# A change to a kernel

A Trainium2 kernel in Tile for eight cores. Each change is traced through the code before it is run; then its result is given, and at the end why.

## The inputs

From the reference program:

~~~python
D_MODEL = 1024
BATCH = 1
SEQ = 1024
DEPTH = 2
GRID_W = 64
CTX_LEN = 256
D_MIX = D_MODEL
D_RET = D_MIX // 2
D_RWKV = D_MIX - D_RET
HEAD_DIM = 64
N_RET_HEADS = D_RET // HEAD_DIM
N_RWKV_HEADS = D_RWKV // HEAD_DIM
RET_CHUNK = 128
LORA_W = 64
LORA_A = 64
SHIFT_K = 3
D_SHIFT = 3 * D_RWKV + LORA_W + LORA_A
D_IN = 4 * D_RET + D_SHIFT + D_RWKV
ROPE_BASE = 10000.0
NORM_EPS = 1e-6
RWKV_GN_EPS = 64e-5
IN_SPLITS = [D_RET, 2 * D_RET, 3 * D_RET, 4 * D_RET, 4 * D_RET + D_SHIFT]
RWKV_SPLITS = [D_RWKV, 2 * D_RWKV, 3 * D_RWKV, 3 * D_RWKV + LORA_W]
kernel_name = 'hymba_retention_rwkv7_prefix_dit'
~~~

The reference program's inputs, by name, type and shape, before any split over the cores:

~~~text
x: bfloat16 [1, 1024, 1024]
c: bfloat16 [1, 1024]
ctx: bfloat16 [1, 256, 1024]
c_ctx: bfloat16 [1024]
norm_w: bfloat16 [2, 1024]
w_mod: bfloat16 [2, 1024, 3072]
b_mod: bfloat16 [2, 3072]
w_in: bfloat16 [2, 1024, 4224]
ret_log_gamma: bfloat16 [2, 2, 8]
ret_norm_w: bfloat16 [2, 512]
rwkv_shift_w: bfloat16 [2, 3, 1664]
rwkv_w0: bfloat16 [2, 2, 512]
rwkv_w2: bfloat16 [2, 2, 64, 512]
rwkv_a0: bfloat16 [2, 2, 512]
rwkv_a2: bfloat16 [2, 2, 64, 512]
rwkv_k_k: bfloat16 [2, 512]
rwkv_k_a: bfloat16 [2, 512]
rwkv_r_k: bfloat16 [2, 8, 64]
rwkv_ln_w: bfloat16 [2, 512]
rwkv_ln_b: bfloat16 [2, 512]
w_out: bfloat16 [2, 1024, 1024]
final_norm_w: bfloat16 [1024]
~~~

## The kernel

This version passes the check below. Parts that the changes do not touch are left out, as marked.

~~~python
import math
import ml_dtypes
import numpy as np
import concourse.bass as bass
from concourse import mybir
from concourse.kernels.custom_comms.mesh import (
    tile_mesh_allgather_device,
    tile_mesh_alltoall_device,
)
from concourse.libnrt import PhysicalAddress
from concourse.replica_groups import get_dma_mask_from_physical, logical_to_physical_core_id
BF = mybir.dt.bfloat16
F32 = mybir.dt.float32
ACT = mybir.ActivationFunctionType
OP = mybir.AluOpType
ALL = ("core_a", "core_b", "hbm")
GROUPS = [list(range(8))]
L = 2
NCH = 20
DECAY = -0.5 * math.exp(-0.5)
def input_shard_spec():
    return {
# ... lines 23 to 38 left out
def _constants():
# ... lines 40 to 59 left out
    def two(f, b=None):
        return np.concatenate([f, f if b is None else b], 0).astype(np.float64)
    cols["mxn"] = -two(lo & b16)
    cols["mxt"] = -two(up & b16)
# ... lines 64 to 75 left out
    for k, v in cols.items():
        off[k] = (p, p + v.shape[1])
        p += v.shape[1]
        parts.append(v)
    cst = np.concatenate(parts, 1).astype(ml_dtypes.bfloat16)
# ... lines 81 to 92 left out
    for k, v in f.items():
        foff[k] = (p, p + v.shape[1])
        p += v.shape[1]
        fparts.append(v)
    fc = np.concatenate(fparts, 1).astype(ml_dtypes.bfloat16)
# ... lines 98 to 104 left out
def kernel(tc, ins, outs):
# ... lines 106 to 115 left out
    ) as pa, tc.psum_pool(name="pb", bufs=2) as pb, tc.psum_pool(name="pz", bufs=2) as pz:
        def A(dt=F32):
            return pa.tile([128, 512 if dt == F32 else 1024], dt, name="A", tag="A")
        def B(dt=F32):
            return pb.tile([128, 512 if dt == F32 else 1024], dt, name="B", tag="B")
        def Zt():
            return pz.tile([128, 512], F32, name="Z", tag="Z")
        mm = nc.tensor.matmul
        V, S, G = nc.vector, nc.scalar, nc.gpsimd
        load = {"a": 0.0, "v": 0.0}
        box = {}
        def cost(e, n):
            load[e] += 60 + 1.04 * n if e == "v" else 80 + 0.83 * n
        def evac(o, i, n=512, e=None):
            if e is None:
                e = "a" if load["a"] <= load["v"] else "v"
            cost(e, n)
            if e == "a":
                return S.copy(o, i)
            return V.tensor_copy(o, i)
        def sync_after(a, b):
            tc.add_manual_dep(a.ins, b.ins.name, mybir.DependencyInfo(mybir.DependencyClass.Sync, mybir.DependencyReason.DATA), reason="order")
        def after(a, b):
            tc.add_manual_dep(a.ins, b.ins.name, mybir.DependencyInfo(mybir.DependencyClass.NoSync, mybir.DependencyReason.DATA), reason="order")
        cst = cp.tile([128, cst_np.shape[1]], BF, name="cst")
        r0t = cp.tile([30, 128], BF, name="r0t")
        rows = cp.tile([36, 128], BF, name="rows")
        crow = cp.tile([16, 128], BF, name="crow")
        wm = cp.tile([128, L, 8, 384], BF, name="wm", tag="wo")
        xs = cp.tile([128, 1024], BF, name="xs", tag="xs")
        cs_ = cp.tile([32, 1024], BF, name="cs_", tag="cs_")
        SD, GD, AD = nc.sync.dma_start, nc.gpsimd.dma_start, nc.scalar.dma_start
# ... lines 148 to 159 left out
        def load_wi(l, js, dep=None):
            if wi[l] is None:
                wi[l] = cp.tile([128, 8, 640], BF, name=f"wi{l}", tag="wi")
# ... lines 163 to 172 left out
        def load_wo(l, dep=None):
            wo[l] = cp.tile([128, 8, 1024], BF, name=f"wo{l}", tag="wo")
            for h in range(2):
                x = SD(out=wo[l][64 * h : 64 * h + 64],
                   in_=ins["w_out"][l, 512 * h : 512 * h + 512, :].rearrange("(r p) n -> p r n", p=64))
                if dep is not None:
                    sync_after(x, dep)
        V.memset(rows[:], 0.0)
        sw = ins["rwkv_shift_w"]
        def both(v, src):
            GD(out=rows[2 * v : 2 * v + 2, :].rearrange("p (d f) -> p d f", d=2),
               in_=src.unsqueeze(1).to_broadcast([2, 2, 64]))
        w2 = cp.tile([65, L, 128], BF, name="w2")
        xb = cp.tile([128, L, 128], BF, name="xb")
        lgb = cp.tile([128, 4], BF, name="lgb")
# ... lines 188 to 206 left out
        def C(k, p0=0, p1=128):
            return cst[p0:p1, CO[k][0] : CO[k][1]]
        ident = C("id")
        def const(v, name):
            t = cp.tile([128, 1], F32, name=name)
            V.memset(t[:], v)
            return t
        eps6 = const(1e-6, "eps6")
        epsm = const(1e-6, "epsm")
        V.memset(epsm[64:128], 64e-5)
        b10 = const(10.0 * math.log(2.0), "b10")
        one1 = cp.tile([128, 128], BF, name="one1")
        V.memset(one1[:], 1.0 / 1024)
        cth = cp.tile([16, 128], F32, name="cth")
        csl = cp.tile([16, 128], BF, name="csl")
        S.activation(cth[:], crow[:], ACT.Tanh, scale=0.5)
        ch_ = cp.tile([16, 128], F32, name="ch_")
        V.tensor_scalar(ch_[:], cth[:], 0.5, 0.5, OP.mult, OP.add)
        V.tensor_tensor(csl[:], ch_[:], crow[:], OP.mult)
        pst = B(BF)
        nc.tensor.transpose(pst[:, 0:16], csl[:], ident[0:16, 0:16])
        cT = cp.tile([128, 16], BF, name="cT")
        V.tensor_copy(cT[:], pst[:, 0:16])
        pst2 = B(BF)
        nc.tensor.transpose(pst2[:, 0:30], r0t[:], ident[0:30, 0:30])
        vec0 = cp.tile([128, 30], F32, name="vec0")
        V.tensor_copy(vec0[:], pst2[:, 0:30])
        md, scl, shb = [None] * L, [None] * L, [None] * L
        def adaln(l):
            mds = cp.tile([128, 3, 2], F32, name=f"mds{l}")
            pm = B()
            for m in range(3):
                for k in range(8):
                    mm(pm[:, 2 * m : 2 * m + 2], lhsT=wm[:, l, k, m * 128 : m * 128 + 128], rhs=cT[:, k::8],
                       start=(k == 0), stop=(k == 7))
            box["mds"] = V.tensor_tensor(mds[:], pm[:, 0:6].rearrange("p (m d) -> p m d", d=2),
                            vec0[:, 3 * l : 3 * l + 3].unsqueeze(2).to_broadcast([128, 3, 2]), OP.add)
            m = cp.tile([128, 8, 6], F32, name=f"md{l}")
            tile_mesh_allgather_device(
                tc, m[:], mds[:].rearrange("p m d -> p (m d)"), "R p f -> S p R f", replica_groups=GROUPS
            )
            md[l] = m[:].rearrange("p r (m d) -> p (r m) d", m=3)
            scl[l] = cp.tile([128, 8, 2], F32, name=f"scl{l}")
            V.scalar_tensor_tensor(scl[l][:], md[l][:, 8:16, :], 1.0,
                                   vec0[:, 6 + 8 * l : 14 + 8 * l].unsqueeze(2).to_broadcast([128, 8, 2]),
                                   OP.add, OP.mult)
            shb[l] = cp.tile([128, 8, 2], BF, name=f"shb{l}")
            V.tensor_copy(shb[l][:], md[l][:, 0:8, :])
        adaln(0)
        xT = cp.tile([128, 8, 160], F32, name="xT")
        hsC = cp.tile([128, 8, 32], BF, name="hsC")
        hsA = cp.tile([128, 8, 64], BF, name="hsA")
        hsB = cp.tile([128, 8, 64], BF, name="hsB")
        hC = cp.tile([128, 8, 8, 32], BF, name="hC")
        hA = cp.tile([128, 8, 8, 64], BF, name="hA")
        hB = cp.tile([128, 8, 8, 64], BF, name="hB")
        rsx = cp.tile([128, 160], F32, name="rsx")
        b3 = cp.tile([128, 2], F32, name="b3")
        hx = cp.tile([128, 160], BF, name="hx")
        W = 1283
        xP = wp.tile([128, W], BF, name="xP")
        def new_u():
            box["u"] = wp.tile([128, 8, 160], F32, name="u", tag="KR")
            box["sqx"] = wp.tile([128, 8, 160], BF, name="sqx", tag="qk")
        new_u()
        for h in range(4):
            p = A(BF)
            for k in range(2):
                kt = 2 * h + k
                nc.tensor.transpose(p[:, k * 160 : k * 160 + 32], cs_[:, kt * 128 : kt * 128 + 128], ident[0:32, 0:32])
                nc.tensor.transpose(p[:, k * 160 + 32 : k * 160 + 160], xs[:, kt * 128 : kt * 128 + 128], ident)
            pv = p[:, 0:320].rearrange("p (a b) -> p a b", a=2)
            V.tensor_copy(xT[:, 2 * h : 2 * h + 2, :], pv)
            S.activation(box["sqx"][:, 2 * h : 2 * h + 2, :], xT[:, 2 * h : 2 * h + 2, :], ACT.Square)
        def lnexp():
            return S.preload_act_table_set("natural_log_exp_and_others")
        def warm(n, rhs):
            p = Zt()
            for _ in range(n):
                mm(p[:], lhsT=one1[:], rhs=rhs, start=True, stop=True)
        def norm_x(t0):
            p = B()
            for k in range(8):
                mm(p[:, t0:160], lhsT=one1[:], rhs=box["sqx"][:, k, t0:160], start=(k == 0), stop=(k == 7))
            S.activation(rsx[:, t0:160], p[:, t0:160], ACT.Ln, bias=eps6[:])
            S.activation(rsx[:, t0:160], rsx[:, t0:160], ACT.Exp, scale=-0.5)
        def gathers(*triples):
            with tc.collective(replica_groups=GROUPS, shared_outs=[o for o, _, _ in triples], sems=len(triples)) as cc:
                incs = [cc.remote_dma_broadcast_einops(o, i, remote_sem=sem, repeat=pat)
                        for (o, i, pat), sem in zip(triples, cc.sems)]
                for (o, _, _), inc, sem in zip(triples, incs, cc.sems):
                    cc.wait_inc(sem, inc, acquire=[o])
        def scale_u(l, j):
            S.mul(box["u"][:, j, 32:160], xT[:, j, 32:160], scl[l][:, j, 0:1])
            G.tensor_scalar(box["u"][:, j, 0:32], xT[:, j, 0:32], scl[l][:, j, 1:2], None, OP.mult)
        def norm_h(l):
            norm_x(0)
            if l == 0:
                x = V.tensor_tensor(box["u"][:], xT[:], rsx[:].unsqueeze(1).to_broadcast([128, 8, 160]), OP.mult)
                after(x, box["mds"])
            def mul(dst, a, b):
                if l == 0:
                    d = 1 if a == 0 else 0
                    return V.tensor_tensor(dst[:], box["u"][:, :, a:b], scl[l][:, :, d : d + 1].to_broadcast([128, 8, b - a]), OP.mult)
                return V.tensor_tensor(dst[:], box["u"][:, :, a:b], rsx[:, a:b].unsqueeze(1).to_broadcast([128, 8, b - a]), OP.mult)
            warm(6, box["sqx"][:].rearrange("p a b -> p (a b)")[:, 0:512])
            mul(hsC, 0, 32)
            mul(hsA, 32, 96)
            x = mul(hsB, 96, 160)
            p, pb3 = B(), A()
            for src, c0, n in ((hsC, 0, 32), (hsA, 32, 64), (hsB, 96, 64)):
                for k in range(8):
                    mm(p[:, c0 : c0 + n], lhsT=wi[l][:, k, 384:512], rhs=src[:, k, :], start=(k == 0), stop=(k == 7))
            for k in range(8):
                mm(pb3[:, 0:2], lhsT=wi[l][:, k, 384:512], rhs=shb[l][:, k, :], start=(k == 0), stop=(k == 7))
            V.tensor_copy(b3[:], pb3[:, 0:2])
            V.tensor_scalar(hx[:, 0:32], p[:, 0:32], b3[:, 1:2], None, OP.add)
            V.tensor_scalar(hx[:, 32:160], p[:, 32:160], b3[:, 0:1], None, OP.add)
            gathers(
                (hC[:], hsC[:], "R p k f -> S p R k f"),
                (xP[:, 1:257].rearrange("p (r f) -> p r f", r=8), hx[:, 0:32], "R p f -> S p R f"),
                (xP[:, 258:1282].rearrange("p (r f) -> p r f", r=8), hx[:, 32:160], "R p f -> S p R f"),
                (hA[:], hsA[:], "R p k f -> S p R k f"),
                (hB[:], hsB[:], "R p k f -> S p R k f"),
            )
            warm(10, hsB[:].rearrange("p k f -> p (k f)"))
            return x
        pl0 = lnexp()
        last_h = norm_h(0)
        first_h = last_h
        late = []
        fc = cp.tile([128, fc_np.shape[1]], BF, name="fc")
        late.append(SD(out=fc[:], in_=d_fc[:]))
        rope = cp.tile([128, 2, 1024], BF, name="rope")
        late.append(SD(out=rope[:], in_=d_rope[:]))
        late.append(SD(out=wm[:, 1], in_=ins["w_mod"][1, :, :].rearrange("(k p) n -> p k n", p=128)))
        def FC(k, p0=0, p1=128):
            return fc[p0:p1, FO[k][0] : FO[k][1]]
        dummy = cp.tile([128, 1], BF, name="dummy")
        gate_op = G.tensor_copy(dummy[:], hsB[:, 7, 63:64])
        rkP = wp.tile([128, W], BF, name="rkP")
        vP = wp.tile([128, W], BF, name="vP")
        addT = wp.tile([128, 1280], BF, name="addT")
        gate = wp.tile([128, 1280], BF, name="gate")
        txw = wp.tile([65, 1280], BF, name="txw")
        XTE = wp.tile([128, NCH, 80], BF, name="XTE")
        X2F = wp.tile([128, NCH, 80], BF, name="X2F")
        O1 = wp.tile([128, NCH, 64], BF, name="O1")
        O2 = wp.tile([128, NCH, 64], BF, name="O2")
        Y1 = wp.tile([128, NCH, 64], BF, name="Y1")
        ZN = wp.tile([128, NCH, 64], BF, name="ZN")
        mixT = wp.tile([128, 8, 160], BF, name="mixT")
        got = wp.tile([128, 8, 160], BF, name="got")
# ... lines 360 to 362 left out
        pst = B(BF)
        nc.tensor.transpose(pst[:, 0:36], rows[:], ident[0:36, 0:36])
        vec = cp.tile([128, 36], F32, name="vec")
        with tc.issue_after(last_h.ins):
            V.tensor_copy(vec[:], pst[:, 0:36])
        lg = cp.tile([128, 4], F32, name="lg")
        lgd = cp.tile([128, 2], F32, name="lgd")
        T = []
        def tables(l):
            t = {}
            def mk(name, shape, dt=BF):
                t[name] = cp.tile(shape, dt, name=f"{name}_{l}")
                return t[name]
            def v(i):
                return vec[:, 2 * i + l : 2 * i + l + 1]
            def vs(b, i):
                return vec[:, b + 3 * l + i : b + 3 * l + i + 1]
            drk, dx, dv = mk("drk", [128, 3, 128]), mk("dx", [128, 3, 128]), mk("dv", [128, 3, 128])
            hv = mk("hv", [128, 4], F32)
            X = V if l == 0 else G
# ... lines 383 to 408 left out
        def ret_tables(l):
            t = T[l]
            def mk(name, shape, dt=BF):
                t[name] = cp.tile(shape, dt, name=f"{name}_{l}")
                return t[name]
            lf, lb = lg[:, 2 * l : 2 * l + 1], lg[:, 2 * l + 1 : 2 * l + 2]
            dm, d2 = mk("dm", [128, 128]), cp.tile([128, 2, 128], F32, name="d2", tag="d2")
# ... lines 416 to 431 left out
        def flat(name):
            tag = free.pop(0)
            o = wp.tile([128, 1280], BF, name=name, tag=tag)
            held[name] = tag
            return o
        def mat(name):
            tag = free.pop(0)
            held[name] = tag
            return wp.tile([128, NCH, 64], BF, name=name, tag=tag)
        def drop(*names):
            for n in names:
                free.append(held.pop(n))
        SEGS = [(0, 256), (256, 512), (768, 512)]
        CG = [(0, 4), (4, 8), (12, 8)]
        def bc(k, n, w=64):
            return C(k).unsqueeze(1).to_broadcast([128, n, w])
        def chv(x):
            return x[:].rearrange("p (c t) -> p c t", t=64)
        def layer(l):
            t = T[l]
            last = l == L - 1
            def vv(i):
                return vec[:, 2 * i + l : 2 * i + l + 1]
            bia = wp.tile([128, 5, 2], F32, name="bia")
            def bias(j):
                p = B()
                for k in range(8):
                    mm(p[:, 0:2], lhsT=wi[l][:, k, j * 128 : j * 128 + 128], rhs=shb[l][:, k, :], start=(k == 0), stop=(k == 7))
                V.tensor_copy(bia[:, j], p[:, 0:2])
            def steps(j, fin, which=(0, 1, 2)):
                for i in which:
                    h, n = ((hC, 256), (hA, 512), (hB, 512))[i]
                    p = B()
                    for k in range(8):
# ... lines 466 to 469 left out
                        if k == 7:
                            fin(i, p[:, 0:n].rearrange("p (r f) -> p r f", r=8), n,
                                bia[:, j, (1 if i == 0 else 0) : (2 if i == 0 else 1)])
                        yield
            def gemm(j, fin, which=(0, 1, 2)):
                for _ in steps(j, fin, which):
                    pass
            queue = []
            def fill(n, pin=None):
                box["pin"] = pin
                for _ in range(n):
                    while queue:
                        try:
                            next(queue[0])
                            break
                        except StopIteration:
                            queue.pop(0)
                box["pin"] = None
            def view(tile, i, c0, l0):
                if i == 0:
                    return tile[:, c0 : c0 + 256].rearrange("p (r f) -> p r f", r=8)
                return tile[:, l0 : l0 + 1024].rearrange("p (r f) -> p r f", r=8)[:, :, 64 * (i - 1) : 64 * i]
            def to_buf(dst, c0, l0, engs):
                def fin(i, p, n, b):
                    cost(engs[i], n)
                    if engs[i] == "v":
                        box["ev"] = V.tensor_scalar(view(dst, i, c0, l0), p, b, None, OP.add)
                    else:
                        box["ev"] = S.activation(view(dst, i, c0, l0), p, ACT.Identity, bias=b)
                return fin
            def convs(seg, *args):
                tok0, n = seg
                b = tok0 + (1 if tok0 < 256 else 2)
                for tap in range(3):
                    for ps, p0, lhs, c0, src, r0, rev in args:
                        w = src[r0 : r0 + 64, b + tap - 1 : b + tap - 1 + n].rearrange("p (c t) -> p c t", t=64)
                        if rev:
                            w = w[:, :, ::-1]
                        mm(ps[p0 : p0 + 64, 0:n], lhsT=lhs[r0 : r0 + 64, tap, c0 : c0 + 64], rhs=w,
                           start=(tap == 0), stop=(tap == 2))
            def prod(Lf, Rf, fin, n=64, add=None, f=()):
                groups = CG if n <= 64 else [(5 * i, 5) for i in range(4)] if n <= 100 else [(4 * i, 4) for i in range(5)]
                for gi, (c0, per) in enumerate(groups):
                    p = A()
                    if add is not None:
                        mm(p[:, 0 : per * n], lhsT=ident, rhs=add(c0, per), start=True, stop=False)
                    for i in range(per):
                        for d in range(2):
                            q = slice(64 * d, 64 * d + 64)
                            o = p[q, i * n : i * n + n]
                            rr = Rf(c0 + i, d, q)
                            if len(rr.shape) == 3:
                                o = o.rearrange("p (a b) -> p a b", a=rr.shape[1])
                            x = mm(o, lhsT=Lf(c0 + i, d, q), rhs=rr, start=add is None, stop=add is None or i == per - 1)
                    fin(c0, per, p[:, 0 : per * n].rearrange("p (c t) -> p c t", t=n))
                    box["lastp"] = x
                    fill(f[gi] if gi < len(f) else 0, x)
            def M(x):
                return lambda c, d, q: x[q, c]
            def into(o, e=None):
                return lambda c0, n, p: evac(o[:, c0 : c0 + n], p, 64 * n, e)
            def P(o, Lm, Rm, e=None):
                prod(M(Lm), M(Rm), into(o, e))
                return o
            def mask(o, k, sl=None):
                def fin(c0, n, p):
                    cost("v", 64 * n)
                    V.tensor_tensor(o[:, c0 : c0 + n], p, bc(k, n), OP.mult)
                return fin
            tanhs = []
            e1x = wp.tile([128, NCH, 65], BF, name="e1x", tag="e1x")
            V.memset(e1x[:, :, 0:1], 1.0)
            tha = flat("tha")
            for sg in SEGS:
                a, n = sg
                p, pa2 = A(), A()
                convs(sg, (p, 0, t["dx"], 0, xP, 0, False), (pa2, 0, t["dx"], 0, xP, 64, False),
                      (pa2, 64, t["dx"], 64, xP, 64, True))
                tanhs.append(S.activation(txw[0:64, a : a + n], p[0:64, 0:n], ACT.Tanh))
                tanhs.append(S.activation(tha[:, a : a + n], pa2[:, 0:n], ACT.Tanh, scale=0.5, bias=t["hv"][:, 2:3]))
            lw = flat("lw")[:].rearrange("p (a b) -> p a b", b=128)
            for a, n in SEGS:
                p = A()
                for i in range(n // 128):
                    mm(p[:, i * 128 : i * 128 + 128], lhsT=txw[:, a + i * 128 : a + i * 128 + 128], rhs=w2[:, l], start=True, stop=True)
                thz = wp.tile([128, 512], F32, name="thz", tag="f", bufs=3)
                tanhs.append(S.activation(thz[:, 0:n], p[:, 0:n], ACT.Tanh, scale=0.5))
# ... lines 557 to 562 left out
            if l == 0:
                for x in late:
                    sync_after(x, box["ev"])
            else:
                load_wo(l, dep=box["ev"])
            ei = flat("ei")
            pc_ = wp.tile([128, NCH], F32, name="pcd")
            for a, n in SEGS:
                p = A()
                for i in range(n // 128):
                    c = a // 128 + i
                    mm(p[0:64, i * 128 : i * 128 + 128], lhsT=lw[:, c, 0:64], rhs=C("tif"), start=True, stop=True)
                    mm(p[64:128, i * 128 : i * 128 + 128], lhsT=lw[:, c, 64:128], rhs=C("tib"), start=True, stop=True)
                pv = p[:, 0:n].rearrange("p (c t) -> p c t", t=64)
                cs = slice(a // 64, (a + n) // 64)
# ... lines 578 to 583 left out
            for sg in SEGS:
                a, n = sg
                pk, pr = A(), A()
                convs(sg, (pk, 0, t["drk"], 0, rkP, 64, False), (pr, 64, t["drk"], 64, rkP, 0, True),
                      (pk, 64, t["drk"], 64, rkP, 64, True), (pr, 0, t["drk"], 0, rkP, 0, False))
                V.tensor_copy(k2[:, a : a + n], pk[:, 0:n])
                S.activation(sq[:, a : a + n], pk[:, 0:n], ACT.Square, scale=vv(1))
                evac(r2[:, a : a + n], pr[:, 0:n], n, "v" if a == 256 else "a")
            pl_ = lnexp()
            for x in tanhs:
                after(pl_, x)
            with tc.issue_after(pl_.ins):
                rn = flat("rn")
                for a, n in SEGS:
                    p = A()
                    mm(p[:, 0:n], lhsT=C("ob"), rhs=sq[:, a : a + n], start=True, stop=True)
                    lnt = wp.tile([128, 512], F32, name="lnt", tag="f", bufs=3)
                    S.activation(lnt[:, 0:n], p[:, 0:n], ACT.Ln, scale=float(2.0**20))
# ... lines 602 to 604 left out
            qk = wp.tile([128, 1280], BF, name="qk", tag="qk")
            gh = wp.tile([128, 1280], BF, name="gh")
            def fin_gate(i, p, n, b):
                c0, w = (0, 256) if i == 0 else (256 + 512 * (i - 1), 512)
                box["gl"] = S.activation(view(gh, i, 0, 256), p, ACT.Identity, bias=b)
            gmul = []
            def silu(lo, hi):
                n = hi - lo
                gm = wp.tile([128, 512], BF, name="gm", tag="gm", bufs=3)
                e = wp.tile([128, 512], F32, name="ge", tag="f", bufs=3)
                V.tensor_scalar(gm[:, 0:n], gh[:, lo:hi], -80.0, None, OP.max)
                S.activation(e[:, 0:n], gm[:, 0:n], ACT.Exp, scale=-1.0)
                S.activation(e[:, 0:n], e[:, 0:n], ACT.Ln, bias=1.0)
                S.activation(gm[:, 0:n], e[:, 0:n], ACT.Exp, scale=-1.0)
                gmul.append((lo, hi, gm))
            gemm(0, to_buf(qk, 0, 256, "aaa"))
            bias(4)
            gemm(4, to_buf(vP, 1, 258, "aaa"), (0,))
            if not last:
                gemm(1, fin_gate, (0,))
            queue.append(steps(4, to_buf(vP, 1, 258, "aaa"), (1, 2)))
# ... lines 626 to 633 left out
            KR = wp.tile([128, NCH, 2, 64], BF, name="KR", tag="KR")
# ... lines 635 to 656 left out
            def kr0(c, d, q):
                return KR[q, c, 0]
            def kr(c, d, q):
                return KR[q, c].rearrange("p a b -> p (a b)")
            load["a"] = load["v"] = 0.0
            XN, Ar = mat("XN"), mat("Ar")
            BT, HT = mat("BT"), mat("HT")
            XT = XTE[:, :, 0:64]
            BG = wp.tile([128, NCH, 2, 64], BF, name="BG")
            BH, GT = BG[:, :, 0, :], BG[:, :, 1, :]
            def fin_two(o1, m1, o2, m2):
                def fin(c0, n, p):
                    cost("v", 64 * n)
                    V.tensor_tensor(o1[:, c0 : c0 + n], p[:, :, 0:64], bc(m1, n), OP.mult)
                    evac(o2[:, c0 : c0 + n], p[:, :, 64:128], 64 * n, "a")
                    G.tensor_tensor(o2[:, c0 : c0 + n], o2[:, c0 : c0 + n], bc(m2, n), OP.mult)
                return fin
            def fin_a(c0, n, p):
                cost("v", 64 * n)
                V.tensor_tensor(XN[:, c0 : c0 + n], p, bc("mxn", n), OP.mult)
                evac(Ar[:, c0 : c0 + n], p, 64 * n, "a")
            def small(o):
                return lambda c0, n, p: evac(o[:, c0 : c0 + n], p, 16 * n, "v")
            prod(kr0, M(bt), fin_a)
            prod(M(bt), kr, fin_two(XT, "mxt", GT, "mi"), n=128)
            S1 = wp.tile([128, NCH, 16], BF, name="S1")
            S2 = wp.tile([128, NCH, 16], BF, name="S2")
            S3 = wp.tile([128, NCH, 16], BF, name="S3")
            X2T, F1 = X2F[:, :, 0:64], X2F[:, :, 64:80]
            def fin_x2(c0, n, p):
                cost("v", 16 * n)
                evac(X2T[:, c0 : c0 + n], p[:, :, 0:64], 64 * n)
                V.tensor_tensor(F1[:, c0 : c0 + n], p[:, :, 64:80], bc("e16", n, 16), OP.add)
# ... lines 690 to 698 left out
            KB = wp.tile([128, NCH, 128], BF, name="KB")
            def toks(src, dst):
                for c0, n in CG:
                    p = A()
                    for i in range(n):
                        for d in range(2):
                            q = slice(64 * d, 64 * d + 64)
                            mm(p[q, i * 64 : i * 64 + 64], lhsT=src(c0 + i, d, q), rhs=ident[q, q], start=True, stop=True)
                    evac(dst[:, c0 : c0 + n], p[:, 0 : 64 * n].rearrange("p (a b) -> p a b", b=64), 64 * n)
            t1 = flat("t1")[:, 0:1024]
            t2 = flat("t2")[:, 0:1024]
            G.tensor_tensor(t1, qk[:, 256:1280], rope[:, 0], OP.mult)
            for h in range(2):
                p = A()
                hs = slice(512 * h, 512 * h + 512)
                mm(p[:], lhsT=C("rot"), rhs=qk[:, 256 + 512 * h : 768 + 512 * h], start=True, stop=True)
                evac(t2[:, hs], p[:], 512, "a")
                G.tensor_tensor(t2[:, hs], t2[:, hs], rope[:, 1, hs], OP.mult)
# ... lines 717 to 730 left out
            def fin_t16(c0, n, p):
                cost("v", 64 * n)
                V.tensor_tensor(T16T[:, c0 : c0 + n].rearrange("p c (b j) -> p c b j", b=4),
                                p.unsqueeze(2).to_broadcast([128, n, 4, 16]),
                                C("m16").rearrange("p (b j) -> p b j", b=4).unsqueeze(1).to_broadcast([128, n, 4, 16]), OP.mult)
# ... lines 736 to 739 left out
            vPr = wp.tile([64, W], BF, name="vPr", tag="vPr")
            V.tensor_copy(vPr[:, 641:1283], vP[64:128, 0:642][:, ::-1])
            S.copy(vPr[:, 0:641], vP[64:128, 642:1283][:, ::-1])
            for c0, n in CG:
                p = A()
                for i in range(n):
                    b = (c0 + i) * 64 + (1 if c0 < 4 else 2)
                    for tap in range(3):
                        mm(p[0:64, i * 64 : i * 64 + 64], lhsT=vP[64:128, b + tap - 1 : b + tap + 63],
                           rhs=t["dv"][64:128, tap, 0:64], start=(tap == 0), stop=(tap == 2))
                        s0 = W - 1 - (b + 62 + tap)
                        mm(p[64:128, i * 64 : i * 64 + 64], lhsT=vPr[0:64, s0 : s0 + 64],
                           rhs=t["dv"][0:64, tap, 0:64], start=(tap == 0), stop=(tap == 2))
                evac(V2[:, c0 : c0 + n].rearrange("p a b -> p (a b)"), p[:, 0 : 64 * n], 64 * n)
            toks(kr0, KB[:, :, 0:64])
            def odd(x):
                return lambda c, d, q: x[q, c].rearrange("p (b w j) -> p b w j", b=2, w=2)[:, :, 1, :]
            def odds(o):
                def fin(c0, n, p):
                    evac(o[:, c0 : c0 + n].rearrange("p c (b w j) -> p c b w j", b=2, w=2)[:, :, :, 1, :],
                         p.rearrange("p c (b j) -> p c b j", b=2), 32 * n)
                return fin
            prod(M(O1), odd(T16T), odds(Y1), n=32, f=(1, 2, 2))
            prod(M(BT), M(V2), lambda c0, n, p: evac(KB[:, c0 : c0 + n, 64:128], p, 64 * n))
            with tc.issue_after(box["lastp"].ins):
                kdt = flat("kdt")[:].rearrange("p (d a b) -> p d a b", d=2, a=10)
                vt = wp.tile([128, 10, 64], BF, name="vt")
                p = A(BF)
                for c in range(10):
                    nc.tensor.transpose(p[:, c * 64 : c * 64 + 64], kr_[:, c * 128 : c * 128 + 128], ident[0:64, 0:64])
                for d in range(2):
                    if d:
                        V.tensor_scalar(kdt[:, d].rearrange("p a b -> p (a b)"), p[:, 0:640], t["kd"][:, d : d + 1], None, OP.mult)
                    else:
                        S.mul(kdt[:, d].rearrange("p a b -> p (a b)"), p[:, 0:640], t["kd"][:, d : d + 1])
                p = A(BF)
                for c in range(10):
                    b0 = c * 128 + (1 if c < 2 else 2)
                    nc.tensor.transpose(p[:, c * 64 : c * 64 + 64], vP[0:64, b0 : b0 + 128], ident[0:64, 0:64])
                evac(vt[:].rearrange("p a b -> p (a b)"), p[:, 0:640], 640, "v")
            prod(M(T16N), odd(Y1), odds(T16T), n=32,
                 add=lambda c0, n: T16T[:, c0 : c0 + n].rearrange("p c (b w j) -> p c b w j", b=2, w=2)[:, :, :, 1, :], f=(1, 2, 2))
            with tc.issue_after(box["lastp"].ins):
                rord = [list(range(10)), [1, 0] + list(range(9, 1, -1))]
                Ss = wp.tile([128, 10, 64], F32, name="Ss", tag="e1x")
                V.memset(Ss[:, 0], 0.0)
                for s0, ns in ((0, 8), (8, 1)):
                    pu = A()
                    for s in range(ns):
                        for d in range(2):
                            c = rord[d][s0 + s]
                            mm(pu[64 * d : 64 * d + 64, s * 64 : s * 64 + 64], lhsT=kdt[:, d, c], rhs=vt[:, c], start=True, stop=True)
                    for s in range(ns):
                        V.scalar_tensor_tensor(Ss[:, s0 + s + 1], Ss[:, s0 + s], t["cd"][:], pu[:, s * 64 : s * 64 + 64], OP.mult, OP.add)
                Sn = wp.tile([128, 10, 64], BF, name="Sn")
                G.tensor_copy(Sn[0:64], Ss[0:64])
# ... lines 796 to 799 left out
            Y2 = wp.tile([128, NCH, 32], BF, name="Y2")
# ... lines 801 to 803 left out
            fill(100)
            if l == 0:
                load_wi(1, [3, 2, 1, 4, 0])
            with tc.issue_after(box["lastp"].ins):
                sc = flat("sc")[:].rearrange("p (a b) -> p a b", b=128)
                for a, n in SEGS:
                    p = A()
                    cs = slice(a // 128, (a + n) // 128)
                    for i in range(n // 128):
                        c = a // 128 + i
                        mm(p[:, i * 128 : i * 128 + 128], lhsT=kr_[:, c * 128 : c * 128 + 128], rhs=qr[:, c * 128 : c * 128 + 128],
                           start=True, stop=True)
                    V.tensor_tensor(sc[:, cs], p[:, 0:n].rearrange("p (c t) -> p c t", t=128),
                                    t["dm"][:].unsqueeze(1).to_broadcast([128, n // 128, 128]), OP.mult)
                Qd = flat("Qd")[:].rearrange("p (a b) -> p a b", b=128)
                q3 = qr.rearrange("p (c t) -> p c t", t=128)
                G.tensor_tensor(Qd[0:64], q3, t["qd"][:, 0].unsqueeze(1).to_broadcast([64, 10, 128]), OP.mult)
                x = V.tensor_tensor(Qd[64:128], q3, t["qd"][:, 1].unsqueeze(1).to_broadcast([64, 10, 128]), OP.mult)
                drop("qr", "kr", "kdt")
            sync_after(x, box["lastp"])
            KH = mat("KH")
            prod(M(bt), M(dg), into(BH))
            prod(M(kt), M(dg), into(KH))
            if not last:
                silu(0, 256)
            silu(256, 768)
            silu(768, 1280)
            WU = wp.tile([128, NCH, 128], BF, name="WU")
            flip = [0]
            def fin_wu(c0, n, p):
                flip[0] ^= 1
                cost("v" if flip[0] else "a", 512)
                if flip[0]:
                    V.tensor_scalar(WU[:, c0 : c0 + n], p, -1.0, None, OP.mult)
                else:
                    S.mul(WU[:, c0 : c0 + n], p, -1.0)
            prod(M(T16T), M(KB), fin_wu, n=128)
            def wk(c, d, q):
                return WU[q, c, 0:64]
            MT, QT = mat("MT"), mat("QT")
            for c0, per in [(4 * i, 4) for i in range(5)]:
                p = A()
                pv = p[:].rearrange("p (c a t) -> p c a t", a=2, t=64)
                cs = slice(c0, c0 + per)
                for i in range(per):
                    for d in range(2):
                        q = slice(64 * d, 64 * d + 64)
                        mm(p[q, i * 128 : i * 128 + 128], lhsT=wk(c0 + i, d, q),
                           rhs=BG[q, c0 + i].rearrange("p a b -> p (a b)"), start=(i == 0), stop=False)
                mm(pv[:, :, 0, :], lhsT=ident, rhs=dg[:, cs], start=False, stop=True)
                evac(MT[:, cs], pv[:, :, 0, :], 256, "a")
                V.tensor_tensor(QT[:, cs], pv[:, :, 1, :], KR[:, cs, 1, :], OP.add)
            drop("BT", "T16T", "T16N", "kt", "bt", "dg")
            for lo, hi, gm in gmul:
                G.tensor_tensor(gate[:, lo:hi], gh[:, lo:hi], gm[:, 0 : hi - lo], OP.mult)
            order = [list(range(NCH)), [3, 2, 1, 0] + list(range(19, 3, -1))]
            Zh = wp.tile([128, NCH, 64], BF, name="Zh", tag="vPr")
            V.memset(Zh[:, 0], 0.0)
            for s in range(NCH - 1):
                o = Zt()
                for d in range(2):
                    c = order[d][s]
                    q = slice(64 * d, 64 * d + 64)
                    mm(o[q, 0:64], lhsT=KH[q, c], rhs=V2[q, c], start=True, stop=False)
                for d in range(2):
                    c = order[d][s]
                    q = slice(64 * d, 64 * d + 64)
                    mm(o[q, 0:64], lhsT=BH[q, c], rhs=WU[q, c, 64:128], start=False, stop=False)
                for d in range(2):
                    c = order[d][s]
                    q = slice(64 * d, 64 * d + 64)
                    mm(o[q, 0:64], lhsT=MT[q, c], rhs=Zh[q, s], start=False, stop=True)
                S.copy(Zh[:, s + 1], o[:, 0:64])
                for X, s0, s1 in ((G, 0, 4), (G, 4, 10), (G, 10, 16), (V, 16, 20)):
                    if s + 1 == s1 - 1:
                        c0 = 0 if s0 == 0 else 24 - s1
                        X.tensor_copy(ZN[0:64, s0:s1], Zh[0:64, s0:s1])
                        X.tensor_copy(ZN[64:128, c0 : c0 + s1 - s0], Zh[64:128, s0:s1][:, ::-1])
            drop("MT", "KH")
            if l == 0:
                adaln(1)
                load_wo(0)
            vT = flat("vT")
            for sg in SEGS:
                a, n = sg
                p = A()
                for c in range(n // 128):
                    convs((a + 128 * c, 128), (p[:, 128 * c : 128 * c + 128], 64, t["dv"], 64, vP, 64, False))
                V.tensor_copy(vT[64:128, a : a + n], p[64:128, 0:n])
            for a, n in SEGS:
                p = A()
                mm(p[64:128, 0:n], lhsT=t["rkl"][0:64], rhs=rk[0:64, a : a + n], start=True, stop=True)
                V.tensor_tensor(addT[64:128, a : a + n], p[64:128, 0:n], vT[64:128, a : a + n], OP.mult)
                V.tensor_scalar(addT[64:128, a : a + n], addT[64:128, a : a + n], t["hv"][64:128, 1:2], None, OP.add)
            drop("rk", "vT")
            def groups(x, sl):
                return x[:].rearrange("p (g f) -> p g f", f=256)[:, sl]
            for pc3 in ([0], [2, 3], [1, 4]):
                if last and pc3 == [0]:
                    continue
                ng = len(pc3)
                n = 256 * ng
                p = A()
                for gi, gg in enumerate(pc3):
                    for i in range(2):
                        c = 2 * gg + i
                        o = p[0:64, gi * 256 + i * 128 : gi * 256 + i * 128 + 128]
                        mm(o, lhsT=vt[:, c], rhs=sc[:, c], start=True, stop=False)
                        mm(o, lhsT=Sn[:, c], rhs=Qd[:, c], start=False, stop=True)
                    for i in range(4):
                        c = 4 * gg + i
                        o = p[64:128, gi * 256 + i * 64 : gi * 256 + i * 64 + 64]
                        mm(o, lhsT=V2[:, c], rhs=HT[:, c], start=True, stop=False)
                        mm(o, lhsT=WU[:, c, 64:128], rhs=GT[:, c], start=False, stop=False)
                        mm(o, lhsT=ZN[:, c], rhs=QT[:, c], start=False, stop=True)
                sl = slice(pc3[0], pc3[-1] + 1, (pc3[1] - pc3[0]) if ng > 1 else 1)
                ysq = wp.tile([128, 512], BF, name="ysq", tag="ysq", bufs=2)
                S.activation(ysq[:, 0:n], p[:, 0:n], ACT.Square)
                box["ysq"] = ysq
                pn = B()
                mm(pn[:, 0:n], lhsT=C("on"), rhs=ysq[:, 0:n], start=True, stop=True)
                rs = wp.tile([128, 512], F32, name="rs", tag="f", bufs=3)
                S.activation(rs[:, 0:n], pn[:, 0:n], ACT.Ln, bias=epsm[:])
                S.activation(rs[:, 0:n], rs[:, 0:n], ACT.Exp, scale=-0.5)
                yb = wp.tile([128, 512], BF, name="yb", tag="yb", bufs=2)
                yv = yb[:, 0:n].rearrange("p (g f) -> p g f", f=256)
                V.scalar_tensor_tensor(yb[:, 0:n], p[:, 0:n], t["hv"][:, 0:1], rs[:, 0:n], OP.mult, OP.mult)
                V.tensor_tensor(yv, yv, groups(addT, sl), OP.add)
                if pc3 == [0]:
                    V.tensor_tensor(mixT[:, :, 0:32], yb[:, 0:n].rearrange("p (r f) -> p r f", f=32),
                                    gate[:, 0:256].rearrange("p (r f) -> p r f", f=32), OP.mult)
                else:
                    sl2 = slice(sl.start - 1, sl.stop - 1, sl.step)
                    V.tensor_tensor(mixT[:, :, 32:160].rearrange("p (g r) f -> p g r f", r=2)[:, sl2],
                                    yb[:, 0:n].rearrange("p (g r f) -> p g r f", r=2, f=128),
                                    gate[:, 256:1280].rearrange("p (g r f) -> p g r f", r=2, f=128)[:, sl2], OP.mult)
            drop("Qd", "sc", "V2", "HT", "QT")
            warm(10, box["ysq"][:])
            new_u()
            tile_mesh_alltoall_device(tc, got[:], mixT[:], replica_groups=GROUPS)
            t0 = 32 if last else 0
            if last:
                fin = cp.tile([128, 8, 128], BF, name="fin", tag="xs")
                box["pf"] = [A(BF), A(BF)]
            for j in range(8):
                p = B()
                for r in range(8):
                    mm(p[:, t0:160], lhsT=wo[l][:, r, j * 128 : j * 128 + 128], rhs=got[:, r, t0:160], start=(r == 0), stop=(r == 7))
                if not last:
                    V.scalar_tensor_tensor(xT[:, j, 0:32], p[:, 0:32], md[l][:, 16 + j, 1:2], xT[:, j, 0:32], OP.mult, OP.add)
                V.scalar_tensor_tensor(xT[:, j, 32:160], p[:, 32:160], md[l][:, 16 + j, 0:1], xT[:, j, 32:160], OP.mult, OP.add)
                S.activation(box["sqx"][:, j, t0:160], xT[:, j, t0:160], ACT.Square)
                if not last:
                    scale_u(l + 1, j)
                else:
                    G.tensor_scalar(fin[:, j], xT[:, j, 32:160], vec0[:, 22 + j : 23 + j], None, OP.mult)
                    nc.tensor.transpose(box["pf"][j // 4][:, (j % 4) * 128 : (j % 4) * 128 + 128], fin[:, j], ident)
            if not last:
                norm_h(l + 1)
        for l in range(L):
            layer(l)
        p = A()
        for k in range(8):
            mm(p[:, 0:1], lhsT=box["sqx"][:, k, 32:160], rhs=one1[:, 0:1], start=(k == 0), stop=(k == 7))
        rst = cp.tile([128, 1], F32, name="rst")
        S.activation(rst[:], p[:, 0:1], ACT.Ln, bias=eps6[:])
        S.activation(rst[:], rst[:], ACT.Exp, scale=-0.5)
        ot = cp.tile([128, 1024], BF, name="ot", tag="cs_")
        for h in range(2):
            hs = slice(256 * h, 256 * h + 256)
            S.mul(ot[:, 256 * h : 256 * h + 256], box["pf"][0][:, hs], rst[:])
            V.tensor_scalar(ot[:, 512 + 256 * h : 768 + 256 * h], box["pf"][1][:, hs], rst[:], None, OP.mult)
        land = [x[:].rearrange("p a b c -> p (a b c)").rearrange("p (r f) -> p r f", f=1024) for x in (hA, hB)]
        quarters = [slice(256 * q, 256 * q + 256) for q in (0, 2, 1, 3)]
        with tc.collective(replica_groups=GROUPS, shared_outs=[hA[:], hB[:]], sems=4, alternate_barrier_sems=True) as cc:
            for arm in tc.SwitchCoreId([mybir.EngineType.Pool]):
                rank = arm.logical % 8
                node = arm.node_id_4
                def phys(r):
                    return PhysicalAddress.from_phys(
                        int(logical_to_physical_core_id(arm.logical - rank + r, node)) % 128, node_id=node)
                def mask(r):
                    return get_dma_mask_from_physical(phys(r).phys, phys(0).phys)
                if rank:
                    for sem, q in zip(cc.sems, quarters):
                        cc.remote_dma(land[rank // 4][:, rank % 4, q], ot[:, q], remote_sem=sem, pid=phys(0).pnc,
                                      routing_id=phys(0).rid, dma_engine_mask=mask(rank))
                else:
                    cc.wait_entry_barrier(synchronizes=[hA[:], hB[:]])
                    for sem, q in zip(cc.sems, quarters):
                        cc.wait_inc(sem, sum(bin(mask(r)).count("1") for r in range(1, 8)),
                                    acquire=[x[:, r, q] for x in land for r in range(4)])
        SD(out=out[0, 0:128, :], in_=ot[:])
        for q in quarters:
            AD(out=out[0, 128:512, q].rearrange("(r p) f -> p r f", p=128), in_=land[0][:, 1:4, q])
            SD(out=out[0, 512:1024, q].rearrange("(r p) f -> p r f", p=128), in_=land[1][:, :, q])
~~~

## The check

Each version is built for the chip and then run in the instruction-level simulator with its race detector on. The run must end, and the outputs must be finite and agree with the reference within bounds. A version can fail by a data race, a semaphore race, a deadlock, NaN or inf, wrong values, a read of memory that it has not written, or a refusal by the build. The simulator fills memory that was never written with NaN and refuses most reads of bytes that still belong to an earlier tile. Tile gives a tile its slot at its first write; tiles of one tag take their slots in the order in which the code first writes them, while other ready work may be reordered; a deadlock over slots is found when the kernel is built.

## Change 1, to the kernel above

~~~diff
--- before.py
+++ after.py
@@ -874,7 +874,7 @@
                     q = slice(64 * d, 64 * d + 64)
                     mm(o[q, 0:64], lhsT=MT[q, c], rhs=Zh[q, s], start=False, stop=True)
                 S.copy(Zh[:, s + 1], o[:, 0:64])
-                for X, s0, s1 in ((G, 0, 4), (G, 4, 10), (G, 10, 16), (V, 16, 20)):
+                for X, s0, s1 in ((G, 0, 4), (G, 4, 10), (V, 10, 16), (V, 16, 20)):
                     if s + 1 == s1 - 1:
                         c0 = 0 if s0 == 0 else 24 - s1
                         X.tensor_copy(ZN[0:64, s0:s1], Zh[0:64, s0:s1])
@@ -898,7 +898,7 @@
             drop("rk", "vT")
             def groups(x, sl):
                 return x[:].rearrange("p (g f) -> p g f", f=256)[:, sl]
-            for pc3 in ([0], [2, 3], [1, 4]):
+            for pc3 in ([0], [2, 3], [1], [4]):
                 if last and pc3 == [0]:
                     continue
                 ng = len(pc3)
@@ -939,14 +939,19 @@
                                     gate[:, 256:1280].rearrange("p (g r f) -> p g r f", r=2, f=128)[:, sl2], OP.mult)
             drop("Qd", "sc", "V2", "HT", "QT")
             warm(10, box["ysq"][:])
+            warm(6, mixT[:, 4:8].rearrange("p a b -> p (a b)")[:, 0:512])
             new_u()
             tile_mesh_alltoall_device(tc, got[:], mixT[:], replica_groups=GROUPS)
             t0 = 32 if last else 0
             if last:
                 fin = cp.tile([128, 8, 128], BF, name="fin", tag="xs")
                 box["pf"] = [A(BF), A(BF)]
+                def fin_t(j):
+                    nc.tensor.transpose(box["pf"][j // 4][:, (j % 4) * 128 : (j % 4) * 128 + 128], fin[:, j], ident)
             for j in range(8):
                 p = B()
+                if last and j > 1:
+                    fin_t(j - 2)
                 for r in range(8):
                     mm(p[:, t0:160], lhsT=wo[l][:, r, j * 128 : j * 128 + 128], rhs=got[:, r, t0:160], start=(r == 0), stop=(r == 7))
                 if not last:
@@ -956,15 +961,18 @@
                 if not last:
                     scale_u(l + 1, j)
                 else:
-                    G.tensor_scalar(fin[:, j], xT[:, j, 32:160], vec0[:, 22 + j : 23 + j], None, OP.mult)
-                    nc.tensor.transpose(box["pf"][j // 4][:, (j % 4) * 128 : (j % 4) * 128 + 128], fin[:, j], ident)
+                    V.tensor_scalar(fin[:, j], xT[:, j, 32:160], vec0[:, 22 + j : 23 + j], None, OP.mult)
             if not last:
                 norm_h(l + 1)
+            else:
+                fin_t(6)
+                box["pn"] = A()
+                for k in range(8):
+                    mm(box["pn"][:, 0:1], lhsT=box["sqx"][:, k, 32:160], rhs=one1[:, 0:1], start=(k == 0), stop=(k == 7))
+                fin_t(7)
         for l in range(L):
             layer(l)
-        p = A()
-        for k in range(8):
-            mm(p[:, 0:1], lhsT=box["sqx"][:, k, 32:160], rhs=one1[:, 0:1], start=(k == 0), stop=(k == 7))
+        p = box["pn"]
         rst = cp.tile([128, 1], F32, name="rst")
         S.activation(rst[:], p[:, 0:1], ACT.Ln, bias=eps6[:])
         S.activation(rst[:], rst[:], ACT.Exp, scale=-0.5)
~~~

### Trace

1. The diff, hunk by hunk.
 - ZN copies: the s 10..16 segment moves from `G` to `V` (buffers `Zh`, `ZN`).
 - Output groups: `[1, 4]` becomes `[1], [4]`; tags "ysq", "yb", "f", one A and one B bank per trip.
 - A new `warm(6, mixT[:, 4:8]...[:, 0:512])` before `new_u()`: one Z bank, reads `mixT`.
 - `fin_t(j)`: the transposes of `fin[:, j]` into `box["pf"]` run two trips late.
 - `fin[:, j]` is written by `V` instead of `G`.
 - The final sum moves into `layer`, in bank `box["pn"] = A()`, between `fin_t(6)` and `fin_t(7)`; the tail uses `p = box["pn"]`.

2. ZN copy. For `(V, 10, 16)` the trigger is `s + 1 == 15`, so s = 14, and `c0 = 24 - 16 = 8`. The writes are `ZN[0:64, 10:16]` and `ZN[64:128, 8:14]`, the latter reversed from `Zh[64:128, 10:16]`. Ranges for the lower half over all segments are 0:4, 4:10, 10:16, 16:20; for the upper half 0:4 (c0 = 0), 14:20, 8:14, 4:8. Both halves are covered without overlap. Operands are bf16 SBUF with the same start partition on input and output, legal for VectorE. Slots 10..15 of `Zh` have been written by the `S.copy` of s = 9..14 before the copy is traced, so the tracked dependence orders them. This place is sound.

3. Group indices for `[1]`. `ng = 1`, `n = 256`, `sl = slice(1, 2, 1)`, `sl2 = slice(0, 1, 1)`. The view `mixT[:, :, 32:160]` as `p g r f` with r = 2 has g = 4, so the slice is [128, 1, 2, 128]; `yb[:, 0:256]` as (g r f) is [128, 1, 2, 128]; the `gate` slice has the same shape. For `[4]`, `sl = slice(4, 5, 1)` and `sl2 = slice(3, 4, 1)`, giving mixT rows 6 and 7. `[2, 3]` fills g = 1, 2, so g = 0..3 are all written. Chunk indices for `[4]`: c = 8, 9 and 16..19, all within 10 and 20. `mixT` comes out complete.

4. Partial tiles in these trips. Each trip makes `ysq = wp.tile([128, 512], BF, name="ysq", tag="ysq", bufs=2)` and writes only `S.activation(ysq[:, 0:n], p[:, 0:n], ACT.Square)`. Inside the trip, readers use `ysq[:, 0:n]`, `rs[:, 0:n]`, `yb[:, 0:n]`, so they stay inside what was written. Then `box["ysq"] = ysq` carries the tile out of the loop. The question is who reads it and how widely.

5. The reader is `warm(10, box["ysq"][:])`. In `warm`, `mm(p[:], lhsT=one1[:], rhs=rhs, start=True, stop=True)` streams all 512 columns. Before the change the last trip was `[1, 4]` with ng = 2, n = 512, so the whole tile was written. Now the last trip is `[4]`, n = 256, and columns 256:512 of that tile have no writer under that name.

6. What those bytes hold, layer 0. With two slots, taken in first-write order: `[0]` takes slot 0 and writes 0:256; `[2, 3]` takes slot 1 and writes 0:512; `[1]` takes slot 0 and writes 0:256; `[4]` takes slot 1 and writes 0:256. Bytes 512 to 1023 per partition of slot 1 were last written by the `[2, 3]` tile, which has been released. Could any other line fill them? `ysq` is named only in the square, the `pn` matmul and `box`; the left-out lines lie before this loop and cannot name a tile made inside it. The simulator refuses most reads of bytes that still belong to an earlier tile. Were the slots assigned the other way, the last tile would sit where only 0:256 had ever been written by this tag, again a bad read. The result of the warm matmul being unused does not help, since the read itself is refused.

7. The new `warm(6, ...)`. `mixT[:, 4:8]` flattens to 640 contiguous columns, of which 512 are read: rows 4, 5, 6 and 32 columns of row 7. In layer 0 group `[0]` writes columns 0:32 of all rows, and groups `[2, 3]` and `[4]` write 32:160 of rows 2..5 and 6..7. In layer 1 `[0]` is skipped, but `mixT` is allocated once outside `layer`, so columns 0:32 keep the same tile's layer 0 data. The moving operand is bf16, 128 by 512, one bank of output: the Trainium skill's PSUM page allows up to 512 fp32 columns per matmul. No fault here.

8. Delayed transposes. At j = 2, `fin_t(0)` runs; at j = 7, `fin_t(5)`; then `fin_t(6)` and `fin_t(7)` after the loop. Each `fin[:, j]` is written by its trip before the transpose is traced. j = 0..3 go to `pf[0]` columns 0:512, j = 4..7 to `pf[1]`, each transpose 128 even-length bf16 columns at unit step, which suits the paired word writes that the PSUM page describes. These bf16 transposes never accumulate, so clearing the bank's bits harms nothing. `V.tensor_scalar` reads fp32 SBUF and a [P,1] scalar and writes bf16 SBUF, which is legal.

9. The sum bank. `box["pn"]` is a third A tile beside the two of `pf`, as the former `p = A()` after the layers was. Its accumulation group has its own bank, so `fin_t(7)` cannot clear its bits. `sqx[:, k, 32:160]` for k = 0..7 was written in the loop by `S.activation` with t0 = 32. `box["pn"]` exists when the tail reads it, because layer 1 is last.

10. Weighing. Everything but the first warm-up closes. That read of `ysq[:]` is met already in layer 0, on any schedule, because the final tile is only half written; it needs no race to appear. The forecast is a refused read of bytes that belong to another tile, met before any output is formed.

Verdict before the run: it reads memory that it has not written, or goes out of bounds (chance of passing: 3 in 100).

### Result

The version read memory that it had not written, or went out of bounds.

~~~text
concourse.bass_interp.WorkerFailure: Worker process crashed during simulation: 1 (exit code 1), 5 (exit code 1), 6 (exit code 1)
Worker 1 raised RuntimeError: Attempt to read data for sbuf tensor ysq_2562 (id: 158) accessed memory that's potentially conflicting with
- ysq_2506 (line 920, id: 152)
(The other workers' errors are in this exception's `raised`, and on stderr.)
~~~

## Trying a fix

Steps 5 and 6 found it: ysq_2562 is the half-written tile of `[4]`, read whole by `warm(10, box["ysq"][:])`; ysq_2506 (line 920) is the `[2, 3]` tile whose bytes lie in columns 256:512. The read must stop at column 256, and `warm` must match its output width.

~~~diff
--- before.py
+++ after.py
@@ -284,5 +284,5 @@
             p = Zt()
             for _ in range(n):
-                mm(p[:], lhsT=one1[:], rhs=rhs, start=True, stop=True)
+                mm(p[:, 0 : rhs.shape[-1]], lhsT=one1[:], rhs=rhs, start=True, stop=True)
         def norm_x(t0):
             p = B()
@@ -939,5 +939,5 @@
                                     gate[:, 256:1280].rearrange("p (g r f) -> p g r f", r=2, f=128)[:, sl2], OP.mult)
             drop("Qd", "sc", "V2", "HT", "QT")
-            warm(10, box["ysq"][:])
+            warm(10, box["ysq"][:, 0:256])
             warm(6, mixT[:, 4:8].rearrange("p a b -> p (a b)")[:, 0:512])
             new_u()
~~~

The last trip writes exactly columns 0:256, so the warm-up now reads only its own tile. The other `warm` calls pass two-dimensional operands of 512 columns and keep their width, and nothing reads the Z bank. The split groups, the `mixT` warm-up and the three A banks at the end have not yet run to completion; they add no slot cycle visible in the printed code, so a hidden second fault is the smaller risk. Chance of passing: 88 in 100.

The patched version passed the check.

The patched version passed, though it was not run on a chip. The pass bears out that the half-written `ysq` tile was the only fault that the check met. The patch cures it, since this warm-up no longer reads past column 256 of its tile, and it adds no order. It gives up half of that warm-up: ten matmuls stream 2560 columns in all, where they streamed 5120. The printed code shows no other `warm` call that needs mending.

## Why change 1 failed

The deciding rule is that most reads of bytes which still belong to an earlier tile are refused, even where the result is thrown away. It comes from the stated check, and the message applies it. The passing kernel was protected because its last trip, `[1, 4]`, had n = 512 and filled the tile.

On a chip (not run) the stale values would go into a Z bank that `warm` never reads, and later Z users begin with `start=True`, so only the checker objects.

The trace in hindsight. The forecast was right, by the right cause. Steps 4 to 6 decided it, and they hold. The line that sizes the A pool is left out, but the passing kernel already held three A tiles at that place, as step 9 notes. The patched version keeps them and the change's other edits, so steps 2, 3, 7, 8 and 9 are borne out for the simulator, as parts of one passing run and not each alone.

To carry over. When a loop's last trip is made smaller, check every reader, those outside the loop too, that takes more of a tile than the trip now writes, even a warm-up whose result is discarded.
